# A change to a kernel

A Trainium2 kernel in Tile. Each change is traced through the code before it is run; then its result is given, and at the end why.

## The inputs

From the reference program:

~~~python
D_MODEL = 1024
BATCH = 1
SEQ = 128
DEPTH = 1
DEC_BATCH = 1
DEC_SEQ = 2048
PAST_LEN = 256
GRID_W = 64
HEAD_DIM = 64
N_HEADS = 8
KV_HEADS = 2
REP = N_HEADS // KV_HEADS
ATTN_WIDTH = N_HEADS * HEAD_DIM
KV_WIDTH = KV_HEADS * HEAD_DIM
WINDOW = 128
BLOCK = 128
ROPE_THETA = 10000.0
ROPE_FREQS = HEAD_DIM // 4
SSM_CH = 16
SSM_WIDTH = D_MODEL - ATTN_WIDTH
SSM_GROUPS = SSM_WIDTH // SSM_CH
SSM_STATE = 64
N_DIRS = 2
IN_WIDTH = ATTN_WIDTH + 2 * KV_WIDTH + SSM_WIDTH
D_FF = 2816
CONV_W = 3
EPS = 1e-6
NEG_INF = -1e30
kernel_name = "hymba_s5_prefix_dit_step"
_first_inputs = setup_inputs
_narrow_inputs = setup_inputs
~~~

The reference program's inputs, by name, type and shape:

~~~text
x_prompt: float32 [1, 128, 1024]
x_sample: float32 [1, 2048, 1024]
cache_k: float32 [1, 1, 256, 2, 64]
cache_v: float32 [1, 1, 256, 2, 64]
state_ssm_re: float32 [1, 1, 2, 32, 64]
state_ssm_im: float32 [1, 1, 2, 32, 64]
c: float32 [1, 1024]
c_ctx: float32 [1024]
w_ada: float32 [1, 1024, 6144]
b_ada: float32 [1, 6144]
g_norm1: float32 [1, 1024]
g_norm2: float32 [1, 1024]
w_in: float32 [1, 1024, 1280]
attn_sink: float32 [1, 8]
ssm_lam_re: float32 [1, 2, 32, 64]
ssm_lam_im: float32 [1, 2, 32, 64]
ssm_log_dt: float32 [1, 2, 32]
ssm_b_re: float32 [1, 2, 32, 64, 16]
ssm_b_im: float32 [1, 2, 32, 64, 16]
ssm_c_re: float32 [1, 2, 32, 16, 64]
ssm_c_im: float32 [1, 2, 32, 16, 64]
ssm_d: float32 [1, 32, 16]
ssm_w_glu: float32 [1, 32, 16, 16]
g_out_attn: float32 [1, 512]
g_out_ssm: float32 [1, 512]
w_out: float32 [1, 1024, 1024]
w_up: float32 [1, 1024, 5632]
conv_w: float32 [1, 3, 5632]
conv_b: float32 [1, 5632]
w_down: float32 [1, 2816, 1024]
g_final: float32 [1024]
~~~

## The kernel

This version passes the check below. Parts that the changes do not touch are left out, as marked.

~~~python
import math
from contextlib import ExitStack
import numpy as np
import concourse.bass as bass
import concourse.tile as tile
from concourse import mybir
F32 = mybir.dt.float32
F32R = mybir.dt.float32r
I32 = mybir.dt.int32
AF = mybir.ActivationFunctionType
OP = mybir.AluOpType
PSUM = bass.MemoryType.PSUM
DRAM = bass.MemoryType.DRAM
D = 1024
NT = 17
TOK = 2176
FF = 2816
NCH = 272
# ... lines 19 to 23 left out
BA = (4, 3)
# ... lines 25 to 27 left out
HS = 4
# ... lines 29 to 32 left out
SB = 1
ENG = ('PE', 'Activation', 'DVE', 'Pool', 'SP')
YT, YN, YM = 3, 1, 5
XY = {0: 3, 1: 2}
# ... lines 37 to 46 stand in the diff
TIED = 60
ORDER = list(range(1, NT)) + [0]
LB, WB = (4, 5), (0, 0, 2, 2, 2, 2, 0, 0)
BW = 3
BD = 4
NF = 2
BX, BU, BR = 2, 4, 1
# ... lines 54 to 59 left out
class Kernel:
    def __init__(self, tc, I, O):
        self.tc, self.I, self.O = tc, I, O
        self.nc = tc.nc
        self.V, self.S, self.G, self.T, self.Q = (
            self.nc.vector, self.nc.scalar, self.nc.gpsimd, self.nc.tensor, self.nc.sync)
    def pool(self, name, bufs=1, space=None, side=None):
# ... lines 67 to 72 left out
    def constants(self):
        I, Q, V = self.I, self.Q, self.V
        c = self.consts
        self.ident = c.tile([128, 128], F32, name="ident")
        Q.dma_start(self.ident, I["ident"])
        self.identr = c.tile([128, 128], F32R, name="identr")
        V.tensor_copy(self.identr, self.ident)
        self.mhalf = c.tile([128, 1], F32, name="mhalf")
        V.memset(self.mhalf, -0.5)
# ... lines 82 to 89 stand in the diff
        self.S.activation(th, cc, AF.Tanh, scale=0.5)
        V.scalar_tensor_tensor(th, th, 1.0, cc, op0=OP.add, op1=OP.mult)
        V.tensor_scalar(th, th, 0.5, None, op0=OP.mult)
        V.tensor_copy(self.sc[:, :, 0:2], th)
        V.tensor_tensor(self.sc[:, :, 2:4], th, self.sc[:, :, 0:2], op=OP.subtract)
        self.modc = c.tile([128, 48, 2], F32, name="modc")
    def vectors(self, vr, vp):
        I, Q, V, T = self.I, self.Q, self.V, self.T
        self.vec = self.consts.tile([128, 248], F32, name="vec")
        self.b_ada = self.vec[:, 0:48]
        self.g1, self.g2 = self.vec[:, 48:56], self.vec[:, 56:64]
        self.ga, self.gs = self.vec[:, 64:68], self.vec[:, 68:72]
        self.cw = [self.vec[:, 72 + 44 * i:116 + 44 * i] for i in range(3)]
        self.cb = self.vec[:, 204:248]
# ... lines 104 to 110 stand in the diff
        I, Q, V, T = self.I, self.Q, self.V, self.T
        r2 = vr.tile([88, 128], F32, name="r2")
        r3 = vr.tile([104, 128], F32, name="r3")
        cw = I["conv_w"].rearrange("a w (j p) -> (a w j) p", p=128)
        Q.dma_start(r2, cw[0:88])
        Q.dma_start(r3[0:44], cw[88:132])
        Q.dma_start(r3[44:88], I["conv_b"].rearrange("a (j p) -> (a j) p", p=128))
# ... lines 118 to 124 stand in the diff
        V.tensor_copy(self.vec[:, 72:248], ps[:, 0:176])
    def w_ada(self, k0, nk, c0, n):
        return self.I["w_ada"][0].rearrange("(p k) c -> p k c", k=8)[:, k0:k0 + nk, c0:c0 + n]
# ... lines 128 to 134 stand in the diff
            self.Q.dma_start(raw, self.w_ada(k0, nk, n * c, n))
            w = wp.tile([128, 2, nk, n], F32R, name="was", bufs=bufs[1])
            S.activation(w[:, 0], raw, AF.Copy)
            V.tensor_tensor(w[:, 1], raw, w[:, 0], op=OP.subtract)
            for k in range(nk):
                for b in range(2):
                    T.matmul(ps, self.sc[:, k0 + k, :], w[:, b, k, :], start=(k0 + k + b == 0), stop=(k0 + k + b == 8))
# ... lines 142 to 148 stand in the diff
        V.tensor_tensor(t, pc[:, :, 2:4], self.b_ada[:, m * c:m * c + m, None].to_broadcast([128, m, 2]), op=OP.add)
# ... lines 150 to 172 stand in the diff
    def load_split(self, w, row0, nk, ncol, raw_pool, out, gains, rname, bufs=2):
        for k in range(nk):
            for c0 in range(0, ncol, 512):
                cs = slice(c0, c0 + 512)
                g = gains[:, k:k + 1]
                raw = raw_pool.tile([128, 512], F32, name=rname, bufs=bufs)
                self.Q.dma_start(raw, w[row0 + k * 128:row0 + (k + 1) * 128, cs])
                self.S.activation(out[:, 0, k, cs], raw, AF.Copy, scale=g)
                self.V.scalar_tensor_tensor(out[:, 1, k, cs], raw, g, out[:, 0, k, cs], op0=OP.mult, op1=OP.subtract)
                yield
    def rstd(self, x, n, pool, junk):
        ssq = pool.tile([128, 1], F32, name="ssq", bufs=4)
        self.S.activation(junk, x, AF.Square, accum_out=ssq)
        self.G.tensor_scalar(ssq, ssq, 1.0 / n, 1e-6, op0=OP.mult, op1=OP.add)
        r = pool.tile([128, 1], F32, name="rstd", bufs=4)
        self.G.tensor_tensor(r, ssq, self.mhalf, op=OP.pow)
# ... lines 189 to 191 left out
    def modulated(self, x, st, G, sh0, pool, pp, tag="tp", xb=1, hb=2, tb=2):
        steps = self.modulated_(x, st, G, sh0, pool, pp, tag, xb, hb, tb)
        next(steps)
        return next(steps)
    def modulated_(self, x, st, G, sh0, pool, pp, tag="tp", xb=1, hb=2, tb=2, xa=0):
        V, S, T = self.V, self.S, self.T
        xn = pool.tile([128, D], F32, name="xn", bufs=xb)
        r = self.rstd(x, D, pool, xn)
        if xa:
            S.activation(xn, x, AF.Copy, scale=r)
        else:
            V.tensor_scalar(xn, x, r, None, op0=OP.mult)
        pss = []
        for b in range(2):
            pss.append(pp.tile([128, 4, 128], F32, name=tag, bufs=tb))
            for k in range(4):
                T.transpose(pss[b][:, k, :], xn[:, (4 * b + k) * 128:(4 * b + k + 1) * 128], self.ident)
        yield
        h = pool.tile([128, 8, 128], F32, name="h", bufs=hb)
        for b in range(2):
            for k in range(4):
                kk = 4 * b + k
                S.activation(h[:, kk, :], pss[b][:, k, :], AF.Identity, scale=G[:, kk, st:st + 1],
                             bias=self.modc[:, sh0 + kk, st:st + 1])
        yield h
    def mm3(self, ps, lhs, rhs, nk, first=True, last=True):
# ... lines 218 to 221 left out
    def exp_(self, out, x, p, shape):
        V = self.V
# ... lines 224 to 227 left out
        V.tensor_scalar(n, x, 1.4426950408889634, MAGIC, op0=OP.mult, op1=OP.add)
        V.tensor_scalar(n, n, MAGIC, None, op0=OP.subtract)
# ... lines 230 to 233 left out
        V.tensor_scalar(t, r, co[8], None, op0=OP.mult)
        for k in range(7, 0, -1):
            V.scalar_tensor_tensor(t, t, co[k], r, op0=OP.add, op1=OP.mult)
        V.tensor_scalar(i, n, 127.0, 8388608.0, op0=OP.add, op1=OP.mult)
        V.scalar_tensor_tensor(out, t, 1.0, i.bitcast(F32), op0=OP.add, op1=OP.mult)
    def sincos(self, so, co, x, p, shape):
        V = self.V
# ... lines 241 to 249 left out
        V.tensor_scalar(k, k, MAGIC, None, op0=OP.subtract)
# ... lines 251 to 253 left out
        V.tensor_tensor(z, r, r, op=OP.mult)
# ... lines 255 to 258 left out
        V.scalar_tensor_tensor(s, s, 1.0, r, op0=OP.add, op1=OP.mult)
# ... lines 260 to 262 left out
        V.tensor_scalar(c, c, 1.0, None, op0=OP.add)
        V.tensor_scalar(t, k, 0.25, MAGIC, op0=OP.mult, op1=OP.add)
        V.tensor_scalar(t, t, MAGIC, -4.0, op0=OP.subtract, op1=OP.mult)
        V.tensor_tensor(k, k, t, op=OP.add)
        V.tensor_tensor(t, k, k, op=OP.mult)
        V.tensor_scalar(t, t, 4.0, None, op0=OP.is_equal)
        V.scalar_tensor_tensor(ws, k, 0.0, t, op0=OP.is_equal, op1=OP.subtract)
        V.tensor_scalar(t, k, -1.0, None, op0=OP.is_equal)
        V.scalar_tensor_tensor(wc, k, 1.0, t, op0=OP.is_equal, op1=OP.subtract)
        V.tensor_tensor(so, ws, s, op=OP.mult)
        V.tensor_tensor(t, wc, c, op=OP.mult)
        V.tensor_tensor(so, so, t, op=OP.add)
        V.tensor_tensor(co, ws, c, op=OP.mult)
        V.tensor_tensor(t, wc, s, op=OP.mult)
        V.tensor_tensor(co, co, t, op=OP.subtract)
    def cmul(self, e, orr, oi, ar, ai, br, bi, t, t2):
# ... lines 279 to 281 left out
        tt(orr, orr, t, op=OP.subtract)
# ... lines 283 to 285 left out
    def ssm_loads(self, p):
        I, Q = self.I, self.Q
        rows = p.tile([128, 2, 64], F32, name="zrows")
# ... lines 289 to 291 left out
        self.zraw = rows, dtl, B, Craw
        for n, nm in enumerate(("ssm_lam_re", "ssm_lam_im", "state_ssm_re", "state_ssm_im")):
            Q.dma_start(rows[32 * n:32 * n + 32], I[nm][0].rearrange("d g s -> g d s") if nm[:3] == "ssm"
                        else I[nm][0, 0].rearrange("d g s -> g d s"))
        for d in range(2):
            Q.dma_start(dtl[64 * d:64 * d + 64], dram(I["ssm_log_dt"], d * 32, [[0, 64], [1, 32]]))
    def ssm_loads2(self):
        I, Q = self.I, self.Q
        B, Craw = self.zraw[2:]
        for n, nm in enumerate(("ssm_b_re", "ssm_b_im")):
            for d in range(2):
                Q.dma_start(B[64 * d:64 * d + 64, n], I[nm][0, d].rearrange("g s p -> s g p"))
        for n, nm in enumerate(("ssm_c_re", "ssm_c_im")):
            for d in range(2):
                Q.dma_start(Craw[:, n, :, d, :], I[nm][0, d].rearrange("(b g) q s -> (g q) b s", b=4))
    def ssm_params(self, keep, p, pp):
        I, Q, V, T, G, S = self.I, self.Q, self.V, self.T, self.G, self.S
# ... lines 309 to 315 left out
        c = self.consts
        self.h0 = c.tile([128, 2, 32], F32, name="h0")
        self.A8 = [c.tile([128, 2, 32], F32, name=f"A8{n}") for n in range(2)]
# ... lines 319 to 332 stand in the diff
                S.activation(self.Cc[:, n], pv, AF.Copy)
                S.activation(self.Cc[:, 2 + n], pv, AF.Copy, scale=-1.0)
            dt = p.tile(sh, F32, name="dt")
# ... lines 336 to 343 left out
            cs = p.tile(sh, F32, name="cs")
            self.sincos(sn, cs, ang, p, sh)
# ... lines 346 to 349 left out
            V.tensor_tensor(ar, mag, cs, op=OP.mult)
# ... lines 351 to 355 left out
            E = [G if c else V for c in SE]
# ... lines 357 to 366 left out
            E[0].tensor_tensor(cf[:, 1], cf[:, 1], t1, op=OP.subtract)
            E[0].tensor_tensor(cf, cf, den[:, None, :].to_broadcast([128, 2, 32]), op=OP.mult)
            tw = p.tile([128, 4, 32], F32, name="tw")
            tw2 = p.tile([128, 4, 32], F32, name="tw2")
            for n in (1, 2, 4):
                b = [128, n, 32]
                self.cmul(E[1], PR[:, n + 1:2 * n + 1], PI[:, n + 1:2 * n + 1],
                          PR[:, n:n + 1].to_broadcast(b), PI[:, n:n + 1].to_broadcast(b),
                          PR[:, 1:n + 1], PI[:, 1:n + 1], tw[:, :n], tw2[:, :n])
            E[2].memset(self.Bb[:, :, 32:33, :], 0.0)
            tb = p.tile([128, 32, 16], F32, name="tb")
            tb2 = p.tile([128, 32, 16], F32, name="tb2")
            bc = [128, 32, 16]
            self.cmul(E[2], self.Bb[:, 0, :32], self.Bb[:, 1, :32],
                      cf[:, 0, :, None].to_broadcast(bc), cf[:, 1, :, None].to_broadcast(bc),
                      B[:, 0], B[:, 1], tb, tb2)
# ... lines 383 to 390 left out
            for (re, im), dst in (((PR[:, 8], PI[:, 8]), self.A8), ((q[:, 0], q[:, 1]), self.A16)):
                E[3].tensor_copy(dst[0], re[:, None, :].to_broadcast([128, 2, 32]))
                E[3].tensor_scalar(dst[1][:, 0], im, -1.0, None, op0=OP.mult)
                E[3].tensor_copy(dst[1][:, 1], im)
    def build_W(self, b, p, pp):
        V, T, S, Q = self.V, self.T, self.S, self.Q
# ... lines 397 to 400 left out
        t2 = p.tile(sh, F32, name="wtmp2", bufs=1)
        P_ = [self.WP[:, n, :, g0:g0 + 4].rearrange("p s g -> p g s")[:, :, :, None].to_broadcast(sh) for n in range(2)]
        B_ = [self.Bb[:, n, g0:g0 + 4][:, :, None, :].to_broadcast(sh) for n in range(2)]
# ... lines 404 to 410 stand in the diff
            S.activation(o[:, g:g + 2], ps, AF.Copy)
        Q.dma_start(self.wtd[b], o)
    def build_cap(self, b, eng, p, pp):
        V, T, Q = self.V, self.T, self.Q
# ... lines 415 to 419 left out
        L = [self.SL[:, n, :, g0:g0 + 4].rearrange("p s g -> p g s")[:, :, :, None].to_broadcast(sh) for n in range(2)]
        C_ = [self.Cc[:, n, g0:g0 + 4][:, :, None, :].to_broadcast(sh) for n in range(4)]
# ... lines 422 to 424 left out
        tt(cap[:, 0], cap[:, 0], t, op=OP.add)
        tt(cap[:, 1], L[0], C_[3], op=OP.mult)
        tt(t2, L[1], C_[2], op=OP.mult)
# ... lines 428 to 435 stand in the diff
                T.matmul(pf[32 * k:32 * k + 32], self.Bb[:64, n, g:g + 2], cap[:64, n, k, 0:8],
                         start=(n == 0), stop=(n == 1), tile_position=(0, 32 * k))
                T.matmul(pb[32 * k:32 * k + 32], self.Bb[64:, n, g:g + 2], cap[64:, n, k, 2:10],
# ... lines 439 to 442 left out
        V.tensor_tensor(dd, dd, pf[:, 0:16], op=OP.add)
        V.tensor_tensor(kt[:, 7], dd, pb[:, 112:128], op=OP.add)
        V.tensor_copy(kt[:, 0:7], pb[:, 0:112].rearrange("p (j q) -> p j q", q=16))
        V.tensor_copy(kt[:, 8:15], pf[:, 16:128].rearrange("p (j q) -> p j q", q=16))
# ... lines 447 to 457 left out
    def state_load(self, b):
        Q = self.Q
        wt = self.ucp.tile([128, 4, 2, 128], F32, name="wt", bufs=BW)
        Q.dma_start(wt, self.wtd[b])
        self.wt.append(wt)
    def prompt_load(self, b, p):
        u2 = p.tile([16, 8, 64], F32, name="uc2", bufs=1)
        self.Q.dma_start(u2, self.ud[0:128, 64 * b:64 * b + 64].rearrange("(c s) w -> c s w", s=8))
        return u2
    def state_turn(self, b, h, u2, u, ug, pu):
        V, S, T = self.V, self.S, self.T
        e = 16 if h == 2 else 128
        ug = ug[:e]
        src = u2 if h == 2 else self.uc[h][:, :, 64 * b:64 * b + 64]
        src = src.rearrange("c s (g q) -> c g s q", q=16)
        if h == 0:
            S.activation(ug, src, AF.Copy)
        else:
            V.tensor_copy(ug, src)
        pu = pu[:, :, :e]
        for g in range(4):
            T.transpose(pu[:, g], ug[:, g].rearrange("c s q -> c (s q)"), self.ident[:e, :e])
        dst = u[:, :, 128 * h:128 * h + e]
        if h == 1:
            V.tensor_copy(dst, pu)
        else:
            S.activation(dst, pu, AF.Copy)
    def state_inputs(self, us, p, pp, fp):
        V, S, G, T, Q = self.V, self.S, self.G, self.T, self.Q
        HS = self.HS
        V.tensor_copy(HS[:64, 0], self.h0[:64])
        V.memset(HS[64:, 0], 0.0)
        p.tile([128, 4, 8, 16], F32, name="ug", bufs=2)
        u2s = {}
        def load(b):
            if len(us) <= b < 8:
                u2s[b] = self.prompt_load(b, p if b % 2 else self.ucp)
        def turn(b):
            if not len(us) <= b < 8:
                return
            u = (p if b % 2 else self.ucp).tile([128, 4, NCH], F32, name="u4", bufs=1)
            u2 = u2s.pop(b)
            for h in range(3):
                self.state_turn(b, h, u2, u, p.tile([128, 4, 8, 16], F32, name="ug", bufs=2),
                                pp.tile([128, 4, 128], F32, name="pu", bufs=3))
            Q.dma_start(self.utd[b], u)
            us.append(u)
# ... lines 505 to 507 left out
        for b in range(8):
# ... lines 509 to 512 left out
                turn(b + 1)
            wt, u = self.wt[b], us[b]
            for k in range(4):
                g = 4 * b + k
# ... lines 517 to 524 stand in the diff
                pass
            yield b
    def fold(self, b, first, p, e):
        HS = self.HS
        sh = [128, 68, 2, 4]
        gs = slice(4 * b, 4 * b + 4)
        A = [self.A8[n][:, None, :, gs].to_broadcast(sh) for n in range(2)]
        for c0 in (first, first + 136):
            ev = HS[:, c0:c0 + 135:2, :, gs]
            od = HS[:, c0 + 1:c0 + 136:2, :, gs]
# ... lines 535 to 539 left out
    def scan(self, p):
        G, HS = self.G, self.HS
        self.fin = self.consts.tile([128, 2, 32], F32, name="fin")
        for j in range(136):
            m0 = p.tile([128, 2, 32], F32, name="m0", bufs=2)
            m1 = p.tile([128, 2, 32], F32, name="m1", bufs=2)
            cur, nxt = HS[:, 2 * j], HS[:, 2 * j + 2]
            G.tensor_tensor(m0, cur, self.A16[0], op=OP.mult)
            G.tensor_tensor(m1, cur[:, ::-1], self.A16[1], op=OP.mult)
            G.tensor_tensor(m0, m0, m1, op=OP.add)
            G.tensor_tensor(nxt, nxt, m0, op=OP.add)
            if j == 127:
                G.memset(HS[:64, 256], 0.0)
            if j == 7:
                G.tensor_copy(self.fin[64:], HS[64:, 16])
                G.tensor_copy(HS[64:, 16], self.h0[64:])
            yield 1.47
        G.tensor_copy(self.fin[:64], HS[:64, 272])
        for b in range(FOLDED):
            yield from self.fold(b, 0, p, G)
    def final_states(self, p, pp):
        V, T, Q = self.V, self.T, self.Q
        ps = pp.tile([64, 128], F32, name="py", bufs=PY)
        T.transpose(ps, self.fin.rearrange("p n g -> p (n g)"), self.ident)
# ... lines 564 to 568 left out
    def ssm_load(self, b, p, bufs=2):
        ut = p.tile([128, 4, NCH], F32, name="uty", bufs=bufs)
# ... lines 571 to 574 left out
    def ssm_mats(self, g0, g1, p):
        Q = self.Q
# ... lines 577 to 581 left out
        self.G.memset(bd, 0.0)
# ... lines 583 to 586 left out
    def ssm_group(self, g, m, bd, ut, cap, py, pg, ha, sq, z):
        V, S, T, HS = self.V, self.S, self.T, self.HS
        c = 0.044715
        k0 = math.sqrt(2.0 / math.pi) * c
        if g < HV:
            V.tensor_copy(ha[:64], HS[:64, 0:272, :, g].rearrange("p c n -> p n c"))
        else:
            S.activation(ha[:64], HS[:64, 0:272, :, g].rearrange("p c n -> p n c"), AF.Copy)
        V.tensor_copy(ha[64:], HS[64:, 271::-1, :, g].rearrange("p c n -> p n c"))
# ... lines 596 to 600 left out
        S.activation(sq, sq, AF.Tanh, scale=k0)
        V.scalar_tensor_tensor(z, sq, 1.0, py, op0=OP.add, op1=OP.mult)
        T.matmul(pg, bd, z, start=True, stop=True)
        S.activation(sq, pg, AF.Tanh, scale=0.25)
        V.scalar_tensor_tensor(z, sq, 1.0, z, op0=OP.add, op1=OP.mult)
        return z
    def ssm_early(self, pre, n, p, pp, fp):
        (ut, cap), (m, bd) = pre
        for g in range(n):
            ps = pp.tile([128, 1024], F32, name="ps")
            ha = p.tile([128, 640], F32, name="sm", bufs=BS)[:, :2 * NCH].rearrange("p (n c) -> p n c", n=2)
            sq = p.tile([128, 640], F32, name="sm", bufs=BS)[:, :NCH]
            z = self.early[g] = fp.tile([128, NCH], F32, name="ze", bufs=n)
            self.ssm_group(g, m[:, g], bd[:, g], ut, cap, ps[:, :NCH], ps[:, 512:512 + NCH], ha, sq, z)
    def ssm_out(self, pre, p, pp):
        V, S, G, T, Q = self.V, self.S, self.G, self.T, self.Q
        loads, mats = pre
        for b in range(8):
# ... lines 619 to 626 left out
            if b + 1 >= FOLDED and b < 7 or b == 0:
                for d in range(b + 1 if b else FOLDED, b + 2):
                    for _ in self.fold(d, 0, p, G):
                        pass
            if b % 2 == 0:
                yc = [p.tile([128, 8, 128], F32, name=f"yc{h}", bufs=2) for h in range(2)]
                yc.append(p.tile([16, 8, 128], F32, name="yc2", bufs=YB))
            for k in range(4):
                g = g0 + k
                z = self.early.pop(g, None)
                if z is None:
                    py = pp.tile([128, NCH], F32, name="py", bufs=PY)
                    pg = pp.tile([128, NCH], F32, name="pg", bufs=PG)
                    z = self.ssm_group(g, m[:, g - gm, :], bd[:, g - gm, :], ut, cap, py, pg,
                                       p.tile([128, 2, NCH], F32, name="ha", bufs=BH), p.tile([128, NCH], F32, name="sq", bufs=BZS),
                                       p.tile([128, NCH], F32, name="z", bufs=BZ))
                pt = pp.tile([128, 3, 128], F32, name="pt", bufs=PT)
                T.transpose(pt[:, 0], z[:, 0:128], self.ident)
                T.transpose(pt[:, 1], z[:, 128:256], self.ident)
                T.transpose(pt[:16, 2], z[:, 256:272], self.ident)
                sl = slice(16 * (g % 8), 16 * (g % 8) + 16)
# ... lines 648 to 654 stand in the diff
            if b % 2 == 1:
                cs = slice(16 * (g0 - 4), 16 * (g0 + 4))
                Q.dma_start(self.mo0[:, cs], yc[2])
                for h in range(2):
                    Q.dma_start(self.yd[128 + 1024 * h:1152 + 1024 * h].rearrange("(c t) w -> c t w", t=8)[:, :, cs], yc[h])
# ... lines 660 to 666 stand in the diff
        for b in range(2):
            V.tensor_tensor(t[:, :, :, b], sv[:, :, :, 1 - b],
                            tv[:, None, :, b].to_broadcast([128, nh, 2, 16]), op=OP.mult)
        V.tensor_tensor(dst, dst, t.rearrange("p h a b c -> p h (a b c)"), op=OP.add)
    def split_keys(self, k, p):
        ks = p.tile([128, 2, 2, 2, 64], F32R, name="ks", bufs=1)
        kb = k[:, :, None, :].to_broadcast([128, 2, 2, 64])
        self.S.activation(ks[:, :, 0], kb, AF.Copy)
        self.V.tensor_tensor(ks[:, :, 1], kb, ks[:, :, 0], op=OP.subtract)
        return ks
    def turn_keys(self, ks, pp, out, tag, bufs):
        pt = pp.tile([128, 2, 2, 128], F32, name=tag, bufs=bufs).bitcast(F32R)
        for v in range(2):
            for a in range(2):
                self.T.transpose(pt[:, v, a], ks[:, v, a].rearrange("p r d -> p (r d)"), self.identr)
        self.S.activation(out, pt, AF.Copy)
    def split_values(self, v, out):
        self.S.activation(out[:, :, 0], v, AF.Copy)
        self.V.tensor_tensor(out[:, :, 1], v, out[:, :, 0], op=OP.subtract)
    def att_setup(self, c, p, pp):
        I, Q, S = self.I, self.Q, self.S
# ... lines 688 to 693 left out
        for j in range(2):
            kc = p.tile([128, 512], F32, name="wow", bufs=2)[:, 0:128].rearrange("p (v d) -> p v d", v=2)
            Q.dma_start(kc, I["cache_k"][0, 0, j * 128:(j + 1) * 128])
            self.turn_keys(self.split_keys(kc, p), pp, self.KC[:, :, :, j * 128:(j + 1) * 128], "pt", 1)
# ... lines 698 to 701 left out
        Q = self.Q
# ... lines 703 to 709 left out
    def slot(self, t):
        return (t or NT) % RING
    def att_tiles(self, i):
        return [0] if i == 0 else [t for t in (i - 1, i, i + 1) if 1 <= t <= 16]
    def scores(self, i, kv, out, p, pp):
        S, V, T = self.S, self.V, self.T
# ... lines 716 to 722 left out
        runs = []
        for j, t in enumerate(tiles):
# ... lines 725 to 727 left out
            else:
                runs.append([j, s, 1])
        nm = p.tile([128, 4], F32, name="nm", bufs=2)
        es = p.tile([128, 4], F32, name="es", bufs=4)
        l = p.tile([128, 4], F32, name="l", bufs=4)
        def exp(hh):
            S.activation(out[hh][:, :W], out[hh][:, :W], AF.Exp, scale=-1.0, bias=nm[:, hh:hh + 1],
# ... lines 735 to 737 left out
            ps = pp.tile([128, 1024], F32, name="ps")
# ... lines 739 to 756 left out
    def values(self, i, kv, sm, o, back, w, p, pp):
        S, V, T = self.S, self.V, self.T
# ... lines 759 to 765 left out
        for j in range(n + LAG):
            if j < n:
                pt = pp.tile([128, 4, 128], F32, name="pt", bufs=3)
                for hh in range(4):
                    T.transpose(pt[:, hh], sm[hh][:, j * 128:(j + 1) * 128], self.ident)
            if j >= LAG:
                st = vs[j - LAG][:, kv].rearrange("p a d -> p (a d)")
                hi, lo = ready.pop(0)
                T.matmul(po, st, hi, start=(j == LAG), stop=False)
                T.matmul(po, st, lo, start=False, stop=(j == n + LAG - 1))
            if j < n:
                hi = p.tile([128, 512], F32R, name="pTh", bufs=3)
                lo = p.tile([128, 512], F32R, name="pTl", bufs=3)
# ... lines 779 to 787 left out
        V.tensor_tensor(l, l, es, op=OP.add)
        V.reciprocal(l, l)
        yield
        pt = pp.tile([128, 4, 128], F32, name="pt", bufs=3)
# ... lines 792 to 839 left out
    def gate_rows(self, blk, streams, p, pp, tag, bufs=2):
# ... lines 841 to 848 left out
    def turned(self, o, p, pp):
        S, V, T = self.S, self.V, self.T
        ps = pp.tile([128, 4, 128], F32, name="tp")
# ... lines 852 to 858 left out
        self.G.tensor_scalar(q, r, 0.25, None, op0=OP.mult)
        return oT, q
    def merge_attn(self, i, o, w, p, pp):
        S, V, T = self.S, self.V, self.T
# ... lines 863 to 869 left out
                ps = pp.tile([128, 4, 128], F32, name="pt", bufs=3)
# ... lines 871 to 876 left out
        for c in range(2):
            t = p.tile([128, 512], F32, name="p1", bufs=1)
            pm = pp.tile([128, 512], F32, name="pt", bufs=3)
            cs = slice(512 * c, 512 * c + 512)
# ... lines 881 to 888 left out
    def merge(self, w, p, pp, upw):
        first = None
        gate = self.gate_rows(16, [1], p, pp, "tp")
        ins, xs = {0: self.merge_inputs(0, p, pp)}, {}
# ... lines 893 to 904 left out
    def merge_inputs(self, i, p, pp):
        Q = self.Q
        rows = slice(i * 128, (i + 1) * 128)
# ... lines 908 to 920 left out
    def merge_ssm(self, i, ins, w, gate, p, pp):
        V, G = self.V, self.G
        (oT, r), p1, x = ins
        for c in range(2):
            pm = pp.tile([128, 512], F32, name="pm", bufs=2)
            cs = slice(512 * c, 512 * c + 512)
# ... lines 927 to 932 left out
    def h2_split(self, i, h, chunks):
        V = self.V
        e0 = 1 if i == 0 else 130 + 128 * (i - 1)
        for c in chunks:
# ... lines 937 to 939 left out
            dst = self.H2[c][:, :, :, a - 436 * c:z - 436 * c]
            src = h[:, :, a - e0:z - e0]
# ... lines 942 to 949 left out
    def up_weights(self, fb, part, p):
        raw = p.tile([128, 8, 128], F32, name="upraw", bufs=BR)
# ... lines 952 to 957 left out
    def ffn_up(self, first, wp, p, rp, pp):
        Q, S, V, T, G = self.Q, self.S, self.V, self.T, self.G
# ... lines 960 to 962 left out
        for fb, c in order:
# ... lines 964 to 980 left out
                S.activation(th[:, :n], res[0][:, :n], AF.Tanh, scale=0.5)
# ... lines 982 to 984 left out
                if fb == 21 and c < DW:
                    down.append(self.down_weights(0, c, rp, wp, "upw", BU))
        return down
    def down_weights(self, half, k, rp, wp, name, bufs):
        raw = rp.tile([128, D], F32, name="dnraw", bufs=BD)
        r0 = (half * 11 + k) * 128
        self.Q.dma_start(raw, self.I["w_down"][0, r0:r0 + 128])
        t = wp.tile([128, 2, D], F32R, name=name, bufs=bufs)
        self.S.activation(t[:, 0], raw, AF.Copy)
        self.V.tensor_tensor(t[:, 1], raw, t[:, 0], op=OP.subtract)
        return t
    def ffn_down(self, half, w, gate, wp, rp, ap, p, pp):
        Q, S, V, T, G = self.Q, self.S, self.V, self.T, self.G
        for k in range(len(w), 11):
            shared = half and 3 <= k < 3 + BU
            w.append(self.down_weights(half, k, rp, self.upw if shared else wp, "upw" if shared else "dnw", BU if shared else 14 - BU))
        for i in range(NT):
# ... lines 1002 to 1005 left out
            S.activation(aT[:, 0], a, AF.Copy)
            V.tensor_tensor(aT[:, 1], a, aT[:, 0], op=OP.subtract)
# ... lines 1008 to 1012 left out
            cols = [slice(0, 512), slice(512, 1024)]
            if half and i == NT - 1:
                cols[1:] = [slice(512, 768), slice(768, 1024)]
            for c, cs in enumerate(cols):
                ps = pp.tile([128, 512], F32, name="dn", bufs=4)[:, :cs.stop - cs.start]
                self.mm3(ps, lambda a_, k: aT[:, a_, k, :], lambda b, k: w[k][:, b, cs], 11)
                V.tensor_tensor(t[:, cs], ps, gate[:, st, cs], op=OP.mult)
                (V if half else G).tensor_tensor(x[:, cs], x[:, cs], t[:, cs], op=OP.add)
                if half:
                    S.activation(t[:, cs], x[:, cs], AF.Square, accum_out=ssq[:, c:c + 1])
                    if c:
                        G.tensor_tensor(ssq[:, 0:1], ssq[:, 0:1], ssq[:, c:c + 1], op=OP.add)
            if half == 0:
                Q.dma_start(self.x1d[i * 128:(i + 1) * 128], x)
            else:
                r = p.tile([128, 1], F32, name="rstd", bufs=2)
                G.tensor_scalar(r, ssq[:, 0:1], 1.0 / D, 1e-6, op0=OP.mult, op1=OP.add)
                G.tensor_tensor(r, r, self.mhalf, op=OP.pow)
                for c in range(2):
                    cs = slice(512 * c, 512 * c + 512)
                    V.scalar_tensor_tensor(x[:, cs], x[:, cs], r, self.gf[:, cs], op0=OP.mult, op1=OP.mult)
                    dst = self.O[0][0] if i == 0 else self.O[1][0, (i - 1) * 128:i * 128]
                    Q.dma_start(dst[:, cs], x[:, cs])
    def in_proj(self, ucs):
        I, V, S, G, T, Q = self.I, self.V, self.S, self.G, self.T, self.Q
        with ExitStack() as es:
            w = es.enter_context(self.pool("win")).tile([128, 8, 2, 1280], F32R, name="win")
            px = es.enter_context(self.pool("t1x"))
            kes = ExitStack()
            kp = kes.enter_context(self.pool("ssmkeep", side="right"))
            xs, us = {}, []
            def load_x(i):
                xs[i] = px.tile([128, D], F32, name="x", bufs=2)
                Q.dma_start(xs[i], self.x_rows(i))
            pp = es.enter_context(self.pool("t1ps", bufs=1, space=PSUM))
# ... lines 1048 to 1054 stand in the diff
                    (V.tensor_copy(hT[:, 0, k], h[:, k]) if len(ks) > 1 or not HA else
                     S.activation(hT[:, 0, k], h[:, k], AF.Copy))
                    V.tensor_tensor(hT[:, 1, k], h[:, k], hT[:, 0, k], op=OP.subtract)
                return hT
            def prep(i):
                steps = turn(i)
                next(steps)
                return split_h(next(steps), [slice(0, 8)])
            zs = ExitStack()
            zp = zs.enter_context(self.pool("zp", side="right"))
# ... lines 1065 to 1071 stand in the diff
                        load_x(0)
                        steps = turn(0)
                    if c == CX:
                        next(steps)
                    if c != 3 and len(ada) > 1:
                        next(ada[-2], None)
                for g in ada:
                    next(g, None)
                self.scale_cols(self.G1, 8, self.g1)
                h0 = next(steps)
                for k in range(8):
                    raw = r0.tile([128, 1280], F32, name="wa", bufs=BA[0])
                    Q.dma_start(raw, I["w_in"][0, k * 128:(k + 1) * 128])
                    S.activation(w[:, k, 0], raw, AF.Copy)
                    (G if k in PW else V).tensor_tensor(w[:, k, 1], raw, w[:, k, 0], op=OP.subtract)
                    if k == KH:
                        nxt = split_h(h0, [slice(m, m + 8 // HS) for m in range(0, 8, 8 // HS)])
                    if k == KX:
                        load_x(1)
# ... lines 1091 to 1096 stand in the diff
            p.tile([128, 2, 2, 128], F32R, name="kT", bufs=1)
            p.tile([128, 2, 2, 64], F32R, name="vs", bufs=1)
            for i in range(NT):
                if i == 0:
# ... lines 1101 to 1124 stand in the diff
                S.activation(u, ps[2], AF.Copy)
                if i > 8:
                    Q.dma_start(self.uc[1][16 * (i - 9):16 * (i - 8)], u)
                else:
                    Q.dma_start(self.ud[i * 128:(i + 1) * 128], u)
# ... lines 1130 to 1147 stand in the diff
                vs = p.tile([128, 2, 2, 64], F32R, name="vs", bufs=1)
# ... lines 1149 to 1162 stand in the diff
                Q.dma_start(self.qtd[i], qT.bitcast(F32))
                if i == 0:
                    self.vectors2(zp, pp)
# ... lines 1166 to 1168 left out
                elif i <= 8:
                    self.build_W(i - 1, bw, pp)
                    self.build_cap(i - 1, G, bw, pp)
# ... lines 1172 to 1178 left out
                    self.nsink = self.consts.tile([128, 8], F32, name="nsink")
                    V.tensor_scalar(self.nsink, self.sink, -1.0, None, op0=OP.mult)
                if i == IS:
# ... lines 1182 to 1188 stand in the diff
        st = ExitStack()
        with st:
            self.consts = st.enter_context(self.pool("consts"))
            dp = st.enter_context(self.pool("scratch", space=DRAM))
            self.ud = dp.tile([1152, 512], F32, name="ud")
            self.qtd = dp.tile([NT, 128, 8, 128], F32, name="qtd")
            self.ktd = dp.tile([NT, 128, 2, 2, 128], F32, name="ktd")
            self.vd = dp.tile([NT, 128, 2, 2, 64], F32, name="vd")
# ... lines 1197 to 1200 left out
            self.utd = dp.tile([8, 128, 4, NCH], F32, name="utd")
# ... lines 1202 to 1206 left out
            us = self.in_proj(ucs)
# ... lines 1208 to 1210 left out
            self.HS = hs.enter_context(self.pool("hs")).tile([128, 273, 2, 32], F32, name="HS")
# ... lines 1212 to 1215 left out
            with self.pool("sin") as p, self.pool("cps", space=PSUM) as pp:
                wl = self.load_split(I["w_out"][0], 0, 4, D, p, w, self.ga, "wow")
                with tc.manual_schedule(engines={ET.SP}):
                    for b in self.state_inputs(us, p, pp, scp):
# ... lines 1220 to 1234 left out
            with self.pool("att") as p, self.pool("attps", bufs=2, space=PSUM) as pp:
                self.attention(scan, w, p, pp)
                self.early = {}
# ... lines 1238 to 1286 left out
def host_consts():
# ... lines 1288 to 1302 left out
    tab = np.zeros((2048, 2, 64), np.float32)
    for h, pos in enumerate((t // 64, t % 64)):
        ang = (pos.astype(np.float32)[:, None] * inv[None, :]).astype(np.float64)
        cs, sn = np.cos(ang).astype(np.float32), np.sin(ang).astype(np.float32)
# ... lines 1307 to 1314 left out
def kernel(**inputs):
# ... lines 1316 to 1323 left out
    outs = [nc.dram_tensor(f"out_{i}_dram", s, mybir.dt.from_np(np.dtype(d)), kind="ExternalOutput").ap()
# ... lines 1325 to 1329 left out
~~~

## The check

Each version is built for the chip and then run in the instruction-level simulator with its race detector on. The run must end, and the outputs must be finite and agree with the reference within bounds. A version can fail by a data race, a semaphore race, a deadlock, NaN or inf, wrong values, a read of memory that it has not written, or a refusal by the build. The simulator fills memory that was never written with NaN and refuses most reads of bytes that still belong to an earlier tile. Tile gives a tile its slot at its first write; tiles of one tag take their slots in the order in which the code first writes them, while other ready work may be reordered; a deadlock over slots is found when the kernel is built.

## Change 1, to the kernel above

~~~diff
--- before.py
+++ after.py
@@ -37,10 +37,15 @@
 UP = (3,)
 DW = 2
 AH = 1
+EA = (0, 1, 3, 5, 6)
+RK, RB, HP, RT, RO = 2, 3, 2, 1, 2
+LE = 17
+AK, GP = (), 19
 UE, AT = 1, 1
+BB, BT, GL, AQ = 2, 2, (), 1
 NE, BZS, YB = 2, 3, 1
 AB, XA, HA, WG = 1, 1, 1, range(8)
-YA = (2, 1)
+YA = ((1, 0, 0), (1, 1, 0))
 IU = 10
 BH, BZ, PY, PG, PT = 2, 3, 3, 2, 2
 HV = 4
@@ -82,8 +87,11 @@
         self.sc = c.tile([128, 8, 4], F32R, name="sc")
         self.scf = th = c.tile([128, 8, 2], F32, name="scf")
         self.G1 = c.tile([128, 8, 2], F32, name="G1")
-        self.ones = c.tile([128, 1], F32, name="ones")
-        V.memset(self.ones, 1.0)
+        ones = c.tile([128, 31], F32, name="ones")
+        V.memset(ones, 0.0)
+        V.memset(ones[:, 15:16], 1.0)
+        self.sel = c.tile([128, 31], F32R, name="sel")
+        V.tensor_copy(self.sel, ones)
         self.G2 = cc = c.tile([128, 8, 2], F32, name="G2")
         Q.dma_start(cc[:, :, 0], I["c"].rearrange("b (p k) -> (b p) k", k=8))
         Q.dma_start(cc[:, :, 1], I["c_ctx"].rearrange("(p k) -> p k", k=8))
@@ -104,7 +112,7 @@
         r1 = vr.tile([56, 128], F32, name="r1")
         Q.dma_start(r1[0:48], I["b_ada"].rearrange("a (j p) -> (a j) p", p=128))
         Q.dma_start(r1[48:56], I["g_norm1"].rearrange("a (j p) -> (a j) p", p=128))
-        ps = vp.tile([128, 512], F32, name="bp", bufs=2)
+        ps = vp.tile([128, 512], F32, name="bp", bufs=BB)
         T.transpose(ps[:, 0:56], r1, self.ident[:56, :56])
         V.tensor_copy(self.vec[:, 0:56], ps[:, 0:56])
     def vectors2(self, vr, vp):
@@ -118,7 +126,7 @@
         Q.dma_start(r3[88:96], I["g_norm2"].rearrange("a (j p) -> (a j) p", p=128))
         Q.dma_start(r3[96:100], I["g_out_attn"].rearrange("a (j p) -> (a j) p", p=128))
         Q.dma_start(r3[100:104], I["g_out_ssm"].rearrange("a (j p) -> (a j) p", p=128))
-        ps = vp.tile([128, 512], F32, name="bp", bufs=2)
+        ps = vp.tile([128, 512], F32, name="bp", bufs=BB)
         T.transpose(ps[:, 0:88], r2, self.ident[:88, :88])
         T.transpose(ps[:, 88:192], r3, self.ident[:104, :104])
         V.tensor_copy(self.vec[:, 56:72], ps[:, 176:192])
@@ -128,7 +136,7 @@
     def ada(self, c, n, nk, wp, pp, bufs, tags):
         V, T, S = self.V, self.T, self.S
         m = n // 128
-        ps = pp.tile([4, n], F32, name=tags[0], bufs=2)
+        ps = pp.tile([4, n], F32, name=tags[0], bufs=1)
         for k0 in range(0, 8, nk):
             raw = wp.tile([128, 1280 if nk == 2 else 1024], F32, name="wa", bufs=bufs[0])
             raw = raw[:, :1024].rearrange("p (k c) -> p k c", k=nk)
@@ -142,7 +150,7 @@
         yield
         r = wp.tile([4, n], F32, name="arow", bufs=1)
         S.activation(r, ps, AF.Copy)
-        pc = pp.tile([128, m, 4], F32, name=tags[1], bufs=2)
+        pc = pp.tile([128, m, 4], F32, name=tags[1], bufs=BB)
         for j in range(m):
             T.transpose(pc[:, j], r[:, 128 * j:128 * j + 128], self.ident[:4, :4])
         t = wp.tile([128, m, 2], F32, name="wat", bufs=1)
@@ -150,23 +158,37 @@
         V.tensor_tensor(self.modc[:, m * c:m * c + m, :], t, pc[:, :, 0:2], op=OP.add)
     def ada_v(self, c, wp, pp):
         V, T = self.V, self.T
-        raw = wp.tile([128, 8, 256], F32, name="wa", bufs=AB)
-        for h in range(2):
-            self.Q.dma_start(raw[:, 4 * h:4 * h + 4], self.w_ada(4 * h, 4, 256 * c, 256))
-        acc = wp.tile([128, 2, 256], F32, name="wacc", bufs=1)
+        acc = wp.tile([128, 512], F32, name="wacc", bufs=1)
         for k in range(8):
+            if k % RK == 0:
+                raw = wp.tile([128, RK, 256], F32, name="wa", bufs=RB)
+                self.Q.dma_start(raw, self.w_ada(k, RK, 256 * c, 256))
             for s in range(2):
-                g = self.scf[:, k, s:s + 1]
+                g, o = self.scf[:, k, s:s + 1], acc[:, 256 * s:256 * s + 256]
                 if k:
-                    V.scalar_tensor_tensor(acc[:, s], raw[:, k], g, acc[:, s], op0=OP.mult, op1=OP.add)
+                    (self.G if c >= GP and s else V).scalar_tensor_tensor(o, raw[:, k % RK], g, o, op0=OP.mult, op1=OP.add)
+                elif s in AK:
+                    self.S.activation(o, raw[:, 0], AF.Copy, scale=g)
                 else:
-                    V.tensor_scalar(acc[:, s], raw[:, k], g, None, op0=OP.mult)
-        pc = pp.tile([128, 2, 2], F32, name="bp", bufs=2)
+                    V.tensor_scalar(o, raw[:, 0], g, None, op0=OP.mult)
+        n = 512 // HP
+        for h in range(HP):
+            cs = slice(n * h, n * h + n)
+            hl = wp.tile([128, 2, n], F32R, name="whl", bufs=1)
+            self.S.activation(hl[:, 0], acc[:, cs], AF.Copy)
+            V.tensor_tensor(hl[:, 1], acc[:, cs], hl[:, 0], op=OP.subtract)
+            for a in range(2):
+                T.matmul(self.rows[:, cs], self.sel[:, 23 - c:39 - c], hl[:, a],
+                         start=(c == 8 and a + h == 0), stop=(c == 23 and a == 1 and h == HP - 1))
+    def ada_columns(self, p, pp):
+        r = p.tile([128, 512], F32, name="wacc", bufs=1)[:16]
+        self.S.activation(r, self.rows, AF.Copy)
+        pc = pp.tile([128, 4, 16], F32, name="bp", bufs=BB)
+        for m in range(4):
+            self.T.transpose(pc[:, m], r[:, 128 * m:128 * m + 128], self.ident[:16, :16])
         for j in range(2):
-            for s in range(2):
-                T.matmul(pc[:, j, s:s + 1], acc[:, s, 128 * j:128 * j + 128], self.ones, start=True, stop=True)
-        V.tensor_tensor(self.modc[:, 2 * c:2 * c + 2, :], pc,
-                        self.b_ada[:, 2 * c:2 * c + 2, None].to_broadcast([128, 2, 2]), op=OP.add)
+            self.V.tensor_tensor(self.modc[:, 16 + j:48:2, :], pc[:, j:4:2].rearrange("p s c -> p c s"),
+                                 self.b_ada[:, 16 + j:48:2, None].to_broadcast([128, 16, 2]), op=OP.add)
     def scale_cols(self, out, blk, g, k0=0, n=8):
         self.V.scalar_tensor_tensor(out[:, k0:k0 + n], self.modc[:, blk + k0:blk + k0 + n, :], 1.0,
                                     g[:, k0:k0 + n, None].to_broadcast([128, n, 2]), op0=OP.add, op1=OP.mult)
@@ -319,14 +341,14 @@
         self.A16 = [c.tile([128, 2, 32], F32, name=f"A16{n}") for n in range(2)]
         rows, dtl, B, Craw = self.zraw
         if True:
-            ps = pp.tile([128, 512], F32, name="bp", bufs=2)
+            ps = pp.tile([128, 512], F32, name="bp", bufs=BB)
             T.transpose(ps[:, :128], rows.rearrange("p d s -> p (d s)"), self.ident)
             lam = p.tile([128, 2, 32], F32, name="lam")
             V.tensor_copy(lam, ps[:, 0:64].rearrange("p (a g) -> p a g", a=2))
             V.tensor_copy(self.h0, ps[:, 64:128].rearrange("p (a g) -> p a g", a=2))
             lr, li = lam[:, 0], lam[:, 1]
             for n in range(2):
-                ps = pp.tile([128, 512], F32, name="bp", bufs=2)
+                ps = pp.tile([128, 512], F32, name="bp", bufs=BB)
                 for b in range(4):
                     T.transpose(ps[:, b * 128:(b + 1) * 128], Craw[:, n, b].rearrange("p d s -> p (d s)"), self.ident)
                 pv = ps.rearrange("p (g q) -> p g q", q=16)
@@ -404,7 +426,7 @@
         self.cmul(self.G if b in WG else V, w[:, 0], w[:, 1], P_[0], P_[1], B_[0], B_[1], t, t2)
         o = p.tile([128, 4, 2, 128], F32, name="wto", bufs=1)
         for g in range(0, 4, 2):
-            ps = pp.tile([128, 2, 2, 128], F32, name="bp", bufs=2)
+            ps = pp.tile([128, 2, 2, 128], F32, name="bp", bufs=BB)
             for gg in range(2):
                 for n in range(2):
                     T.transpose(ps[:, gg, n, :], w[:, n, g + gg].rearrange("p s q -> p (s q)"), self.ident)
@@ -428,8 +450,8 @@
         tt(cap[:, 1], cap[:, 1], t2, op=OP.add)
         Q.dma_start(self.capd[b].rearrange("p n g l q -> p n g (l q)"),
                     cap[:, :, :, 1:9].rearrange("p n g l q -> p n g (l q)"))
-        pf = pp.tile([128, 128], F32, name="bp", bufs=2)
-        pb = pp.tile([128, 128], F32, name="bp", bufs=2)
+        pf = pp.tile([128, 128], F32, name="bp", bufs=BB)
+        pb = pp.tile([128, 128], F32, name="bp", bufs=BB)
         for k in range(4):
             g = g0 + k
             for n in range(2):
@@ -517,8 +539,9 @@
                 for n in range(2):
                     ps = pp.tile([128, 512], F32, name="pst", bufs=4)
                     T.matmul(ps[:, :NCH], wt[:, k, n, :], u[:, k, :], start=True, stop=True)
-                    S.activation(HS[:64, 1:273, n, g], ps[:64, :NCH], AF.Copy)
-                    V.tensor_copy(HS[64:, 1:273, n, g], ps[64:, NCH - 1::-1])
+                    for lo, src in ((0, ps[:64, :NCH]), (64, ps[64:, NCH - 1::-1])):
+                        dst = HS[lo:lo + 64, 1:273, n, g]
+                        S.activation(dst, src, AF.Copy) if (2 * k + n) in EA else V.tensor_copy(dst, src)
             if not AT:
                 turn(b + 1)
             for _ in self.fold(b, 1, fp, G):
@@ -648,7 +671,7 @@
                 for h in (2, 0, 1):
                     e = 16 if h == 2 else 128
                     src = pt[:e, h].rearrange("p (t q) -> p t q", q=16)
-                    if h == 0 or h == 1 and g % YA[0] in YA[1:]:
+                    if YA[g % len(YA)][h]:
                         S.activation(yc[h][:, :, sl], src, AF.Copy)
                     else:
                         V.tensor_copy(yc[h][:, :, sl], src)
@@ -660,7 +683,7 @@
     def rope(self, dst, src, nh, tab, p, nm):
         V = self.V
         n = [128, nh, 64]
-        t = p.tile([128, nh, 2, 2, 16], F32, name="rt" + nm, bufs=1)
+        t = p.tile([128, nh, 2, 2, 16], F32, name="rt" + (nm if RT else ""), bufs=1)
         V.tensor_tensor(dst, src, tab[:, 0:1, :].to_broadcast(n), op=OP.mult)
         sv = src.rearrange("p h (a b c) -> p h a b c", a=2, b=2)
         tv = tab[:, 1].rearrange("p (a b c) -> p a b c", a=2, b=2)
@@ -1048,7 +1071,7 @@
             def turn(i):
                 if 0 < i < NT - 1:
                     load_x(i + 1)
-                return self.modulated_(xs.pop(i), 1 if i == 0 else 0, self.G1, 0, px, pp, xb=2, hb=1, tb=3, xa=XA and i)
+                return self.modulated_(xs.pop(i), 1 if i == 0 else 0, self.G1, 0, px, pp, xb=2, hb=1, tb=BT, xa=XA and i)
             def split_h(h, ks):
                 hT = px.tile([128, 2, 8, 128], F32R, name="hT", bufs=2)
                 for k in ks:
@@ -1065,7 +1088,7 @@
             with self.pool("t0r", side="right") as r0, self.tc.manual_schedule(engines={getattr(ET, ENG[e]) for e in MAN0}):
                 ada = []
                 for c in (0, 2, 1, 3):
-                    ada.append(self.ada(c, 512, 2, r0, pp, BA, ("bp", "bp")))
+                    ada.append(self.ada(c, 512, 2, r0, pp, BA, ("aq" if c in (1, 2) else "au", "bp")))
                     next(ada[-1])
                     if c == 0:
                         self.vectors(r0, pp)
@@ -1091,6 +1114,7 @@
                 self.ssm_loads(zp)
                 self.ssm_loads2()
                 self.dskip()
+            self.rows = pp.tile([16, 512], F32, name="rows")
             p = es.enter_context(self.pool("t1w"))
             rp = es.enter_context(self.pool("t1r"))
             p.tile([128, 8, 128], F32R, name="qT", bufs=1)
@@ -1101,24 +1125,32 @@
                     hTs = [nxt, prep(1)]
                 hT = hTs[i]
                 last = i == NT - 1 and UE
+                if i == NT - 1:
+                    self.ada_columns(rp, pp)
+                    self.scale_cols(self.G2, 32, self.g2)
                 if last:
                     us = [self.ucp.tile([128, 4, NCH], F32, name="u4", bufs=1)]
                     u2 = self.prompt_load(0, self.ucp)
-                    early = lambda h: self.state_turn(0, h, u2, us[0], rp.tile([128, 2, 256], F32, name="wacc", bufs=1).rearrange(
-                        "p a (g s q) -> p (a g) s q", s=8, q=16), pp.tile([128, 4, 128], F32, name="bp", bufs=2))
+                    early = lambda h: self.state_turn(0, h, u2, us[0], rp.tile([128, 512], F32, name="wacc", bufs=1).rearrange(
+                        "p (g s q) -> p g s q", s=8, q=16), pp.tile([128, 4, 128], F32, name="bp", bufs=BB))
                     for h in (0, 2):
                         early(h)
-                if i >= 1:
-                    self.ada_v(7 + i, rp, pp)
+                if i < NT - 1:
+                    self.ada_v(8 + i, rp, pp)
                 ps = [pp.tile([128, 512], F32, name="aq"), pp.tile([128, 256], F32, name="akv"),
                       pp.tile([128, 512], F32, name="au")]
                 outs = ((ps[2], 768), (ps[0], 0), (ps[1], 512))
-                for ks in ([k] for k in range(8)) if i == 0 else (range(8),):
+                def project(outs, ks):
                     for t, c0 in outs:
                         for k in ks:
                             for a, b in ((0, 0), (0, 1), (1, 0)):
                                 T.matmul(t, hT[:, a, k, :], w[:, k, b, c0:c0 + t.shape[1]],
                                          start=(k + a + b == 0), stop=(k == 7 and a == 1))
+                if i == 0:
+                    for k in range(8):
+                        project(outs, [k])
+                else:
+                    project(outs if i < LE else outs[:1], range(8))
                 if AH and i + 2 < NT:
                     hTs.append(prep(i + 2))
                 u = p.tile([128, 512], F32, name="u", bufs=2)
@@ -1130,18 +1162,20 @@
                 if last:
                     early(1)
                     Q.dma_start(self.utd[0], us[0])
+                if i >= LE:
+                    project(outs[1:], range(8))
                 qk = p.tile([128, 10, 64], F32, name="qkv", bufs=2)
                 pq = ps[0].rearrange("p (h d) -> p h d", d=64)
                 pk = ps[1].rearrange("p (h d) -> p h d", d=64)
                 if i == 0:
                     S.activation(qk[:, 0:8], pq, AF.Copy)
                     V.tensor_copy(qk[:, 8:10], pk[:, 0:2])
-                    v0 = p.tile([128, 2, 64], F32, name="v0", bufs=1)
+                    v0 = p.tile([128, 512], F32, name="u", bufs=2)[:, :128].rearrange("p (v d) -> p v d", v=2)
                     S.activation(v0, pk[:, 2:4], AF.Copy)
                     Q.dma_start(self.O[2][0, 0], qk[:, 8:10])
                     Q.dma_start(self.O[3][0, 0], v0)
                 else:
-                    tab = p.tile([128, 2, 64], F32, name="rope", bufs=2)
+                    tab = p.tile([128, 2, 64], F32, name="rope", bufs=RO)
                     Q.dma_start(tab, self.I["rope"][(i - 1) * 128:i * 128])
                     self.rope(qk[:, 8:10], pk[:, 0:2], 2, tab, p, "k")
                     self.rope(qk[:, 0:8], pq, 8, tab, p, "q")
@@ -1149,14 +1183,14 @@
                 self.split_values(pk[:, 2:4], vs)
                 Q.dma_start(self.vd[i], vs.bitcast(F32))
                 kT = p.tile([128, 2, 2, 128], F32R, name="kT", bufs=1)
-                self.turn_keys(self.split_keys(qk[:, 8:10], p), pp, kT, "tp", 3)
+                self.turn_keys(self.split_keys(qk[:, 8:10], p), pp, kT, "tp", BT)
                 Q.dma_start(self.ktd[i], kT.bitcast(F32))
                 qs = p.tile([128, 8, 2, 64], F32R, name="qs", bufs=1)
                 S.activation(qs[:, :, 0], qk[:, 0:8], AF.Copy, scale=0.125)
                 V.scalar_tensor_tensor(qs[:, :, 1], qk[:, 0:8], 0.125, qs[:, :, 0], op0=OP.mult, op1=OP.subtract)
                 qT = p.tile([128, 8, 128], F32R, name="qT", bufs=1)
                 for b in range(2):
-                    pt = pp.tile([128, 4, 128], F32, name="tp", bufs=3).bitcast(F32R)
+                    pt = pp.tile([128, 4, 128], F32, name="tp", bufs=BT).bitcast(F32R)
                     for h in range(4):
                         T.transpose(pt[:, h], qs[:, 4 * b + h].rearrange("p a d -> p (a d)"), self.identr)
                     S.activation(qT[:, 4 * b:4 * b + 4], pt, AF.Copy)
@@ -1182,7 +1216,6 @@
                     self.wt = []
                     for b in range(2):
                         self.state_load(b)
-            self.scale_cols(self.G2, 32, self.g2)
         return us
     def run(self):
         tc, I, Q, V = self.tc, self.I, self.Q, self.V
~~~

### Trace

1. The diff, hunk by hunk.
   - Constants: EA, RK=2, RB=3, HP=2, LE=17, AK=(), GP=19, BB=2, BT=2, YA as a table.
   - `ones` becomes [128,31]; new F32R `sel`.
   - `bp` bufs become BB. `ada`'s `ps` goes to tag `aq` or `au`, bufs 1.
   - `ada_v` accumulates into `self.rows` in PSUM; new `ada_columns`.
   - `state_inputs` splits its copies over ScalarE and VectorE by EA; `ssm_out` picks engines by YA.
   - `tp` drops from 3 to 2. The `ada_v` calls move to i=0..15, and G2 scaling moves to i=16.
   - Projection becomes `project`; `v0` takes tag `u`; `rt` and `rope` keep their names and counts.

2. PSUM banks of `t1ps`. Before: bp 2, tp 3, aq, akv, au, that is 8. After: bp 2, tp 2, aq 1, akv 1, au 1, rows 1, again 8. Each tile is at most 2 KiB per partition. The Trainium skill's PSUM page gives 8 banks of 2 KiB, so the set fits exactly.

3. Are two `tp` slots enough? `modulated_` takes two before its yield and frees both at `S.activation(h[:, kk, :], pss[b]...`. `prep` runs both steps together. Only turn(0) is held across the `ada` work, where the other PSUM tiles are bp, aq and au. `turn_keys` takes one and the qT loop takes two in turn, each with its own evacuation. No third tile must be live.

4. The accumulation in `rows`. For c=8, h=0, a=0, `start` is true: the bank's bits are cleared and columns 0:256 written. h=0, a=1 adds. h=1, a=0 has start false and meets clear bits in columns 256:512, so it overwrites; a=1 adds. For c=9 the bits are set and everything adds. Another start would break this, but `c == 8 and a + h == 0` is true once, and no other tile owns that bank. The Trainium skill's PSUM page states exactly this overwrite-then-add rule.

5. The selector. c=8 uses sel[:, 15:31], whose one at index 15 is column 0. c=15 uses 8:24, column 7. c=23 uses 0:16, column 15. Output row c-8 gets the partition sum of `hl`; the other rows get zeros. lhsT [128,16] and rhs [128,256] give [16,256], which is legal. `whl` is written as F32R by both engines, hi then remainder, so the sum keeps its precision. `whl` has one slot: h=1 waits for h=0's matmuls, which need nothing from h=1.

6. Reading it back. `acc` holds s at 256*s, so rows[c-8, 256s+128j+p]. Transpose m=2s+j gives pc[p, m, c-8]; `pc[:, j:4:2]` is s=0,1 for one j. The destination `modc[:, 16 + j:48:2]` has 16 entries: c=8 lands at 16+j, c=23 at 46+j. That equals the old 2c+j. `b_ada` uses the same slice.

7. Call times. c = 8+i covers 8..23 for i=0..15, the old range. `ada_columns` at i=16 follows the c=23 matmuls. `scale_cols(self.G2, 32, ...)` follows it; g2 is filled by `vectors2` at i=0. The printed reads in this phase are modc 0:16, filled by `ada` before the loop, and G1, filled by `scale_cols` before the loop. No early reader shows.

8. `ada_v` data. With RK=2, raw tiles come at k=0,2,4,6 with three slots; raw[:, k%2] reads the row loaded. AK is empty, so k=0 goes to VectorE. For c>=19 the s=1 half runs as GpSimd `scalar_tensor_tensor` with SBUF operands only, so the PSUM ban does not apply; the Trainium skill does not say more about that op on GpSimd. The halves are disjoint bytes, and `hl` reads after both under tracked dependencies. Space: wa 8192 to 6144 bytes, whl +2048, v0 -512, ones and sel about +224.

9. `wacc` at i=16. `ada_columns` writes partitions 0:16 and transposes only those. `early` then takes [128,512] as 4x8x16, with ug[:e] read over the same e partitions. One slot, in code order, each use ending with its transposes.

10. Slots of `aq` and `au` in the first phase. Order c = 0,2,1,3 gives au, aq, aq, au. Trip c=2 ends with `next(ada[-2])`, evacuating c=0. Trip c=1 writes its matmuls into `aq` before the code reaches c=2's `S.activation(r, ps, AF.Copy)`. Can that block forever? c=1's matmuls wait for that copy, which needs only c=2's matmuls and `arow`. `arow` is freed by c=0's transposes, which precede c=1's matmuls on TensorE. If ScalarE is scheduled freely, the copy goes ahead and frees `aq`.

11. If ScalarE were held to written order, c=1's four `was` copies would stand before it. With three `was` slots the fourth needs c=1's first matmul, which needs `aq`: a cycle. Whether ScalarE is among `MAN0` stands on a left-out line. With TensorE, VectorE or SP in written order alone no cycle forms. c=3's `au` was freed by c=0's evacuation, already in order.

12. The projection. With LE=17, i<17 always, so `project(outs, range(8))` runs for i>=1, and i=0 walks k singly as before; the late call never runs. `v0` takes the second `u` slot at i=0; slot one holds `u` until its DMA, and i=1 reuses it by release.

13. `state_inputs`. Each of eight (k,n) pairs writes both halves: lo=0 forward, lo=64 from `ps[64:, NCH - 1::-1]`, 272 columns from 271 down to 0, all written by the matmul. Start partitions 0 and 64 match source and destination. Both reads of a tile are now on one engine. YA indexes three entries per g; ScalarE and VectorE both read PSUM legally.

14. Weighing. Printed addresses, shapes, bank counts and accumulation flags agree. The riskiest new access is the sixteen-trip group in `rows`, closed by `start=(c == 8 and a + h == 0 ...)` and its private bank. The remaining threat is the `aq` reuse of step 10, which becomes a deadlock only under an ordering the printed lines do not establish; the GpSimd op is a smaller doubt. The forecast is a pass.

Verdict before the run: it passes the check (chance of passing: 68 in 100).

### Result

The version was refused by the build.

~~~text
ValueError: I-3242: Engine Pool is invalid for TensorScalarPtr instruction. Must be DVE. A scalar_tensor_tensor runs only on the Vector engine (DVE), and the compiler refuses the program. Use nc.vector.scalar_tensor_tensor
  line 1360, in kernel: Kernel(tc, aps, outs).run()
  line 1240, in run: us = self.in_proj(ucs)
  line 1139, in in_proj: self.ada_v(8 + i, rp, pp)
  line 169, in ada_v: (self.G if c >= GP and s else V).scalar_tensor_tensor(o, raw[:, k % RK], g, o, op0=OP.mult, op1=OP.add)
~~~

## Trying a fix

The message names the `scalar_tensor_tensor` in `ada_v`, refused on Pool because that operation runs only on the Vector engine. The call is `ada_v(8 + i)`, so c reaches `GP` = 19 at i=11. There s=1 with k=1 selects `self.G` through `self.G if c >= GP and s else V`, a choice that change 1 added. Before it every accumulation was on VectorE. No other printed line gives this operation to GpSimd. A repair has to keep the s=1 half on GpSimd with operations it accepts. `cmul` and the `rstd` code already use GpSimd `tensor_tensor`, also with broadcast operands. A broadcast multiply and an add do the same work. The product can overwrite `raw[:, k % RK]`, whose only other reader, the s=0 step, comes earlier in the code, so no new tile is needed. Raising `GP` would only withdraw the move.

~~~diff
--- before.py
+++ after.py
@@ -166,6 +166,10 @@
             for s in range(2):
                 g, o = self.scf[:, k, s:s + 1], acc[:, 256 * s:256 * s + 256]
-                if k:
-                    (self.G if c >= GP and s else V).scalar_tensor_tensor(o, raw[:, k % RK], g, o, op0=OP.mult, op1=OP.add)
+                if k and s and c >= GP:
+                    rk = raw[:, k % RK]
+                    self.G.tensor_tensor(rk, rk, g.to_broadcast([128, 256]), op=OP.mult)
+                    self.G.tensor_tensor(o, o, rk, op=OP.add)
+                elif k:
+                    V.scalar_tensor_tensor(o, raw[:, k % RK], g, o, op0=OP.mult, op1=OP.add)
                 elif s in AK:
                     self.S.activation(o, raw[:, 0], AF.Copy, scale=g)
~~~

Both new operations are plain fp32 `tensor_tensor` in SBUF, a form the kernel already runs on GpSimd, so the refusal should go. The overwritten row is not read again before its slot is refilled, and the VectorE read before it is a tracked dependency. Space and slot counts stay the same. Any error from rounding is negligible. The main risk left is the `aq` reuse of step 10, which this build error may have hidden. Chance of passing: 77 in 100.

The patched version passed the check.

The run confirms that GpSimd accepts both `tensor_tensor` operations and that the `aq` reuse, unchanged here, does not deadlock in this build; the patched version was not run on a chip. The patch cures the fault and keeps the s=1 half on GpSimd for c from 19. It gives up one overlap: the in-place product must wait for the VectorE read of the same row at s=0. It also issues 70 Pool instructions where 35 were meant.

## Why change 1 failed

The deciding rule is the build's: `scalar_tensor_tensor` exists only on VectorE, wherever its operands lie. Operand memory, shapes and ordering play no part. The lines were protected before because `ada_v` called it as `V.scalar_tensor_tensor` for every c. With the change, the trips c = 19 to 23 with k = 1 to 7 would have issued 35 of them on Pool.

On a chip. The build refuses this version, so no program exists and nothing reaches a chip.

The trace in hindsight. Step 8 reached the instruction: "the s=1 half runs as GpSimd `scalar_tensor_tensor` with SBUF operands only, so the PSUM ban does not apply". It tested the operands' memory and took for granted that the operation exists on Pool. Step 14 then ranked this as "a smaller doubt". The printed code gave a warning: every other printed `scalar_tensor_tensor` is on `V` or `self.V`, while the explicit `self.G` and `G` calls are `tensor_scalar`, `tensor_tensor`, `tensor_copy` and `memset`.

Step 14 put the `aq` reuse of steps 10 and 11 above the certain refusal. The patched version leaves that reuse as it was and passed, so the deadlock that step 11 feared did not arise there. Whether ScalarE is held to written order stands on a left-out line.

To carry over. When a change moves an instruction to GpSimd, check that the operation itself is allowed on Pool, apart from where its operands lie; `scalar_tensor_tensor` is refused there. A conditional engine choice should be expanded over its real index range to see whether the Pool branch is ever taken.
